# A change to a kernel

A Trainium2 kernel in raw Bass. Each change is traced through the code before it is run; then its result is given, and at the end why.

## The inputs

From the reference program:

~~~python
D_MODEL = 1024
BATCH = 1
SEQ = 512
DEPTH = 1
SSD_EXPAND = 2
D_INNER = SSD_EXPAND * D_MODEL
SSD_HEAD_DIM = 64
SSD_HEADS = D_INNER // SSD_HEAD_DIM
SSD_GROUPS = 8
SSD_STATE = 128
SSD_CONV = 5
SSD_CHUNK = 128
CONV_DIM = D_INNER + 2 * SSD_GROUPS * SSD_STATE
ATTN_HEAD_DIM = 64
ATTN_Q_HEADS = D_MODEL // ATTN_HEAD_DIM
ATTN_KV_HEADS = 4
ATTN_WIDTH = ATTN_Q_HEADS * ATTN_HEAD_DIM
KV_WIDTH = ATTN_KV_HEADS * ATTN_HEAD_DIM
WINDOW = 128
BLOCK = 128
N_BUCKETS = 32
MAX_DISTANCE = 128
D_FF = 4 * D_MODEL
EPS = 1e-6
IN_SPLITS = (D_INNER, CONV_DIM, 2 * SSD_HEADS, ATTN_WIDTH, KV_WIDTH, KV_WIDTH, 2 * D_MODEL)
N_IN = sum(IN_SPLITS)
DEPTH_2 = 2
N_A_LAYERS = DEPTH_2 // 2
N_B_LAYERS = DEPTH_2 - N_A_LAYERS
CHUNK = 128
A_WIDTH = 2 * D_MODEL
A_GROUPS = 8
A_GROUP_CH = A_WIDTH // A_GROUPS
HEAD_DIM = 64
N_Q_HEADS = D_MODEL // HEAD_DIM
N_KV_HEADS = 4
Q_PER_KV = N_Q_HEADS // N_KV_HEADS
B_WIDTH = N_Q_HEADS * HEAD_DIM
KV_WIDTH_2 = N_KV_HEADS * HEAD_DIM
def setup_inputs(seed=0):
    out = dict(first_inputs(seed))
    for name, value in second_inputs(seed + 1).items():
        if name != "x":
            out[name + "_2"] = value
    return out
def setup_inputs(seed=0):
    import zlib
    import numpy as np
    out = dict(_drawn_inputs(seed))
    spreads = {}
    factors = {'attn_sink': 8.0, 'a_ln_g_2': 3.626, 'a_ln_b_2': 8.0}
    for name, (base, spread) in spreads.items():
        noise = np.random.default_rng([zlib.crc32(name.encode()), seed]).standard_normal(out[name].shape)
        drawn = base * np.exp(spread * noise) if base else spread * noise
        out[name] = __import__('jax').numpy.asarray(drawn.astype(out[name].dtype))
    for name, factor in factors.items():
        out[name] = (out[name] * factor).astype(out[name].dtype)
    return out
~~~

## The kernel

This version passes the check below. Parts that the changes do not touch are left out, as marked.

~~~python
from contextlib import ExitStack
import math
import numpy as np
import concourse.bass as bass
from concourse import mybir
F32 = mybir.dt.float32
FR = mybir.dt.float32r
ALU = mybir.AluOpType
ACT = mybir.ActivationFunctionType
AX = mybir.AxisListType
P = 128
TOK = 512
NT = TOK // P
DM = 1024
KT = DM // P
NCOL = 512
# ... lines 17 to 25 left out
P_X0, P_Z, P_KV, P_SSD, P_QG, P_GA, P_AO, P_WO = 0, 2, 12, 13, 17, 21, 23, 25
P_MLP, P_V, P_UZ, P_A2O, P_KV2, P_QZ, P_BO, NPAN = 27, 43, 47, 55, 59, 60, 64, 66
O_X0, O_Z, O_KV, O_SSD, O_QG, O_GA, O_AO, O_WO = 0, 2, 12, 13, 15, 19, 21, 23
O_MLP, O_V, O_UZ, O_A2O, O_KV2, O_QZ, O_BO = 25, 37, 41, 49, 51, 52, 56
# ... lines 30 to 39 left out
class Chain:
    def __init__(self, eng, sem):
        self.eng, self.sem, self.n, self.i, self.n0, self.per = eng, sem, 0, None, 0, 0
# ... lines 43 to 58 left out
def two_blocks(nc, d, out):
    ctx = ExitStack()
    with ctx:
        map_start = (nc.sbuf_base + 31) // 32 * 32
        def at(name, offset, shape, dt=F32):
            return nc.alloc_sbuf_tensor_at(name, shape, dt, offset=map_start + offset)
        def sem(name):
            return ctx.enter_context(nc.semaphore(name))
        KB = 1024
        A0, B0, W0, RAW0, X0, R0, C0 = 0, 32 * KB, 96 * KB, 128 * KB, 144 * KB, 160 * KB, 198 * KB
        a_hi = at("a_hi", A0, [P, KT, TOK], FR)
        a_lo = at("a_lo", A0 + 16 * KB, [P, KT, TOK], FR)
        w_hi = at("w_hi", W0, [P, KT, NCOL], FR)
        w_lo = at("w_lo", W0 + 16 * KB, [P, KT, NCOL], FR)
        raw = at("raw", RAW0, [P, KT, NCOL])
# ... lines 74 to 83 left out
        small = at("small", c_at + 4 * KB + 512, [P, 80])
# ... lines 85 to 144 left out
        junk_q = at("junk_q", R0 + 24 * KB, [P, NCOL])
        f_hi = at("f_hi", B0, [P, 16, TOK], FR)
        f_lo = at("f_lo", B0 + 32 * KB, [P, 16, TOK], FR)
        vv = at("vv", B0 + 32 * KB, [P, NT, DI])
        y2 = at("y2", B0 + 32 * KB, [P, NT, 4, TOK], FR)
        gu = at("gu", R0, [P, NT, NCOL])
        sz2 = at("sz2", R0 + 8 * KB, [P, NT, NCOL])
        ln_g = at("ln_g", R0 + 16 * KB, [P, DI])
        ln_b = at("ln_b", R0 + 24 * KB, [P, DI])
# ... lines 154 to 159 stand in the diff
        rel_dram = nc.dram_tensor("rel_rows", (NQ, P * TOK), F32, kind="Internal").ap()
        raw_landed = [sem(f"raw_landed{q}") for q in range(4)]
        hi_done = sem("hi_done")
        lo_done = sem("lo_done")
        step_done = sem("step_done")
        bank_full = sem("bank_full")
        bank_free = sem("bank_free")
        def one_up(count):
            return count + 1
        def load_quarter(eng, p, q):
# ... lines 170 to 173 left out
            eng.dma_start(raw[:, 2 * q:2 * q + 2, :].rearrange("p k n -> p (k n)"), src) \
               .then_inc(raw_landed[q], 16)
        def make_hi(eng, p, k, first=False):
            if k % 2 == 0:
                eng.wait_ge(raw_landed[k // 2], (p + 1) * 16)
            if not first:
                eng.wait_ge(step_done, (p - 1) * 8 + k + 1)
            eng.activation(w_hi[:, k, :], raw[:, k, :], ACT.Copy).then_inc(hi_done, 1)
        def make_lo(eng, p, k):
# ... lines 183 to 188 stand in the diff
            for m in range(4):
                if first and k == 0 and free_wait:
                    eng.wait_ge(bank_free, (og - 1) * 4 + m + 1)
                if before is not None:
                    before(m)
                c = slice(m * P, m * P + P)
                if feature_major:
                    passes = [(w_hi[:, k, c], act_hi), (w_hi[:, k, c], act_lo), (w_lo[:, k, c], act_hi)]
                else:
                    passes = [(act_hi[:, c], w_hi[:, k, :]), (act_hi[:, c], w_lo[:, k, :]), (act_lo[:, c], w_hi[:, k, :])]
                for n, (lhs, rhs) in enumerate(passes):
                    mm = eng.matmul(mb[m][:, :], lhs, rhs, start=(first and k == 0 and n == 0),
                                    stop=(last and k == KT - 1 and n == 2))
                if m == 3:
                    mm.then_inc(step_done, 1)
                elif last and k == KT - 1:
# ... lines 205 to 212 stand in the diff
                if first and k == 0 and not (feature_major and part[0]):
                    eng.wait_ge(bank_free, (og - 1) * 4 + m + 1)
# ... lines 215 to 224 stand in the diff
                    if end:
                        mm.then_inc(step_done, 1)
                elif last and k == KT - 1 and (end or not feature_major):
                    mm.then_inc(bank_full, 1)
        def wait_full(eng, p, og, m):
            if m < 3:
                eng.wait_ge(bank_full, og * 3 + m + 1)
            else:
                eng.wait_ge(step_done, p * 8 + 8)
# ... lines 234 to 242 left out
        class NormOperand:
            def __init__(self, name, src, outs, tiles=KT, src_col=0, banks=(0, 1)):
                self.src, self.outs, self.tiles, self.src_col, self.banks = src, outs, tiles, src_col, banks
                self.turned, self.hi, self.ready = sem(name + "_turned"), sem(name + "_hi"), sem(name + "_ready")
            def pe(self, eng, ks=None, norm=None):
                for k in ks if ks is not None else range(self.tiles):
                    b = ab[self.banks[k % 2]]
                    if k >= 2:
                        eng.wait_ge(self.ready, (k - 1) * len(self.outs))
                    for m in range(NT):
                        if norm is not None and k == 0:
                            norm.pe_wait(eng, m)
                        c = self.src_col + k * P
                        t = eng.transpose(b[:, m * P:m * P + P], self.src[:, m, c:c + P], ident)
                    t.then_inc(self.turned, 1)
            def act(self, eng, ks=None):
                for k in ks if ks is not None else range(self.tiles):
                    eng.wait_ge(self.turned, k + 1)
                    for gain, hi, lo in self.outs:
                        eng.activation(hi(k), ab[self.banks[k % 2]][:, :], ACT.Copy, scale=gain(k)).then_inc(self.hi, 1)
            def dve(self, eng, ks=None):
                for k in ks if ks is not None else range(self.tiles):
                    eng.wait_ge(self.hi, (k + 1) * len(self.outs))
                    for gain, hi, lo in self.outs:
                        eng.scalar_tensor_tensor(lo(k), ab[self.banks[k % 2]][:, :], gain(k), hi(k).bitcast(F32),
                                                 ALU.mult, ALU.subtract).then_inc(self.ready, 1)
        HALVES = ((0, 1), (2, 3))
        class HalfOperand:
            def __init__(self, name, src, outs, banks=(0, 1)):
                self.src, self.outs, self.banks = src, outs, banks
                self.turned, self.hi, self.ready = sem(name + "_turned"), sem(name + "_hi"), sem(name + "_ready")
            def bank(self, i):
                return ab[self.banks[i % 2]]
            def at(self, i):
                return i % KT, slice(i // KT * 2 * P, i // KT * 2 * P + 2 * P)
            def pe(self, eng, i, norm):
                if i >= 2:
                    eng.wait_ge(self.ready, (i - 1) * len(self.outs))
                for q, m in enumerate(HALVES[i // KT]):
                    if i % KT == 0:
                        norm.pe_wait(eng, m)
                    c = i % KT * P
                    t = eng.transpose(self.bank(i)[:, q * P:q * P + P], self.src[:, m, c:c + P], ident)
                t.then_inc(self.turned, 1)
            def act(self, eng, i):
                k, t = self.at(i)
                eng.wait_ge(self.turned, i + 1)
                for gain, hi, lo in self.outs:
                    eng.activation(hi(k)[:, t], self.bank(i)[:, 0:2 * P], ACT.Copy, scale=gain(k)).then_inc(self.hi, 1)
            def dve(self, eng, i):
                k, t = self.at(i)
                eng.wait_ge(self.hi, (i + 1) * len(self.outs))
                for gain, hi, lo in self.outs:
                    eng.scalar_tensor_tensor(lo(k)[:, t], self.bank(i)[:, 0:2 * P], gain(k), hi(k)[:, t].bitcast(F32),
                                             ALU.mult, ALU.subtract).then_inc(self.ready, 1)
# ... lines 298 to 301 left out
        norm_sq, norm_ms, norm_rs, norm_xn = sem("norm_sq"), sem("norm_ms"), sem("norm_rs"), sem("norm_xn")
        class RowNorm:
            def __init__(self, i, dst, junk_t, s):
                self.i, self.dst, self.junk, self.s = i, dst, junk_t, s
            def act(self, eng, ready):
                for m in range(NT):
                    ready(eng, m)
                    if m:
                        eng.wait_ge(norm_sq, self.i * NT + m)
                    eng.activation(self.junk[:, :], x_res[:, m, :], ACT.Square,
                                   accum_out=small[:, self.s + m:self.s + m + 1]).then_inc(norm_sq, 1)
            def act_one(self, eng, m, ready):
                ready(eng, m)
# ... lines 315 to 332 stand in the diff
                eng.wait_ge(norm_sq, self.i * NT + NT)
                v = small[:, self.s:self.s + NT]
                eng.tensor_scalar(v, v, 1.0 / DM, EPS, ALU.mult, ALU.add).then_inc(norm_ms, 1)
            def pool(self, eng):
                eng.wait_ge(norm_ms, self.i + 1)
                v = small[:, self.s:self.s + NT]
                eng.tensor_tensor(v, v, minus_half.broadcast_to((P, NT)), ALU.pow).then_inc(norm_rs, 1)
            def dve_scale(self, eng):
                eng.wait_ge(norm_rs, self.i + 1)
# ... lines 342 to 346 left out
        minus_half = small[:, 0:1]
        res_sq, res_ms, res_rs, res_new, res_gain = sem("res_sq"), sem("res_ms"), sem("res_rs"), sem("res_new"), sem("res_gain")
        class Residual:
            def __init__(self, i, pan, og, gain_row, s, out_panels=2):
                self.i, self.p, self.og, self.gain_row, self.s, self.np = i, pan, og, gain_row, s, out_panels
            def load_gain(self, eng):
                eng.dma_start(g_row[:, :], row_bcast(d[self.gain_row], 0, DM)).then_inc(res_gain, 16)
            def dve_take(self, eng, n, add=False, og=None, p=None, ms=range(NT)):
                og = self.og + n if og is None else og
                p = self.p + (n + 1) * self.np - 1 if p is None else p
                for m in ms:
                    wait_full(eng, p, og, m)
                    f = fb[:, m, n * NCOL:(n + 1) * NCOL]
                    if add:
                        eng.tensor_tensor(f, f, mb[m][:, :], ALU.add).then_inc(bank_free, 1)
                    else:
                        eng.tensor_copy(f, mb[m][:, :]).then_inc(bank_free, 1)
            def act_sq(self, eng, n, og=None, ms=range(NT)):
                og = self.og + n if og is None else og
                for m in ms:
                    i = n * NT + m
                    eng.wait_ge(bank_free, og * 4 + m + 1)
                    if i:
                        eng.wait_ge(res_sq, self.i * 2 * NT + i)
                    eng.activation(junk_q[:, :], fb[:, m, n * NCOL:(n + 1) * NCOL], ACT.Square,
                                   accum_out=small[:, self.s + i:self.s + i + 1]).then_inc(res_sq, 1)
            def dve_gain(self, eng, ch, n, ms=range(NT)):
                eng.wait_ge(res_gain, 16 * (self.i + 1))
                for m in ms:
# ... lines 376 to 391 stand in the diff
                eng.wait_ge(res_new, self.i * NT + m + 1)
        def row_bcast(ap, off, n):
            return bass.AP(ap.tensor, off, [[0, P], [1, n]])
# ... lines 395 to 426 left out
        def pe_turn(eng, g, part):
            bank = part % 2
            if not (isinstance(g, int) and g == 0 and part < 2):
                eng.wait_ge(aux_free[bank], g * 5 + part // 2)
            eng.wait_ge(silu_done, g * 4 + part + 1)
# ... lines 432 to 471 left out
        class Attention:
            def __init__(self, i, width, o, sink):
                self.b, self.w, self.o, self.sink = 2 * i, width, o, sink
                self.k_hh, self.k_ll = (k_hh0, k_hh1[i]), (k_ll0, k_ll1[i])
                self.q_hl = (q_hl0, q_hl1[i])
            def span(self, c):
                lo = max(c - 1, 0)
# ... lines 479 to 516 left out
            def dve_take_q(self, eng, j):
                for m in range(4):
                    for half in range(2):
                        rows, other = slice(half * HP, half * HP + HP), slice(HP - half * HP, 2 * HP - half * HP)
                        eng.wait_ge(q_hi, j * 8 + (self.b * 8 + 2 * m + half + 1))
                        lo = eng.scalar_tensor_tensor(self.q_hl[half][other, m, :], mb[m][rows, :], 0.125,
                                                      self.q_hl[half][rows, m, :].bitcast(F32), ALU.mult, ALU.subtract)
                    lo.then_inc(bank_free, 1)
            def pe_logits(self, eng, j, t, c, og):
# ... lines 526 to 535 left out
                lo, nb, off = self.span(c)
# ... lines 537 to 541 left out
            def pe_turn_p(self, eng, j, t, c):
                n = j * 32 + (self.b * 32 + t * 4 + c)
                lo, nb, off = self.span(c)
# ... lines 545 to 549 left out
            def pe_values(self, eng, j, t, c):
                half = t // 4
                n = j * 32 + (self.b * 32 + t * 4 + c)
                lo, nb, off = self.span(c)
# ... lines 554 to 563 left out
            def dve_logits(self, eng, j, t):
                for c in range(NT):
                    n = j * 32 + (self.b * 32 + t * 4 + c)
                    lo, nb, off = self.span(c)
# ... lines 568 to 613 left out
            def act_turned(self, eng, j, t, cs=range(NT)):
                for c in cs:
                    n = j * 32 + (self.b * 32 + t * 4 + c)
                    lo, nb, off = self.span(c)
# ... lines 618 to 632 left out
            def dve_out(self, eng, j, t):
# ... lines 634 to 636 left out
                eng.tensor_tensor(o, ab[3][:, 0:NT * HP].rearrange("p (c n) -> p c n", c=NT),
                                  small[:, 56:60].unsqueeze(2).broadcast_to((P, NT, HP)), ALU.mult).then_inc(att_out, 1)
# ... lines 639 to 657 left out
        res1 = Residual(0, P_WO, O_WO, "post_mix", 4, 1)
        norm1 = RowNorm(1, fb, junk, 12)
        op1 = HalfOperand("op1", fb, [to_a(lambda k: col("pre_mlp", k))])
        res2 = Residual(1, 0, 0, "post_mlp", 4, 2)
        norm2 = RowNorm(2, fb, junk, 12)
        op2 = HalfOperand("op2", fb, [to_a(lambda k: col("a_pre", k))])
# ... lines 664 to 723 stand in the diff
        bias_landed = sem("bias_landed")
        bg_landed, g_tanh = sem("bg_landed"), sem("g_tanh")
        ga_tanh, ao_mul = sem("ga_tanh"), sem("ao_mul")
# ... lines 727 to 735 left out
        def ao(k):
            return a_hi[:, k, :], a_lo[:, k, :]
        def bo(k):
# ... lines 739 to 745 left out
        def y23(k):
# ... lines 747 to 771 left out
        def _(pool):
            pool.memset(minus_half, -0.5).then_inc(half_set, 1)
# ... lines 774 to 780 left out
            pool.tensor_tensor(wdt_lo[:, :, :], wdt_raw[:, :, :], wdt_hi[:, :, :].bitcast(F32), ALU.subtract).then_inc(dt_w_lo, 1)
# ... lines 782 to 805 left out
            pool.tensor_tensor(f, f, minus_half.broadcast_to((P, NORMED * NT)), ALU.pow).then_inc(y_rs, 1)
            pool.wait_ge(y_rs, 1)
            for g in range(NORMED):
                norm_group(pool, g)
# ... lines 810 to 820 stand in the diff
            pool.wait_ge(v_ms, 1)
            v = small[:, 60:64]
            pool.tensor_tensor(v, v, minus_half.broadcast_to((P, NT)), ALU.pow).then_inc(v_rs, 1)
# ... lines 824 to 835 stand in the diff
            def hi(p, ks=range(KT), first=False):
                for k in ks:
                    make_hi(act, p, k, first)
# ... lines 839 to 851 left out
            act.activation(wdt_hi[:, :, :], wdt_raw[:, :, :], ACT.Copy).then_inc(dt_w_hi, 1)
# ... lines 853 to 856 left out
            act.activation(dt_t[:, :], ab[2][0:64, :], ACT.Copy).then_inc(dt_act, 1)
            act.wait_ge(dt_dve, 1)
            act.activation(sp_t[2][:, :, :], sp_t[1][:, :, :], ACT.Exp, scale=-1.0).then_inc(dt_act, 1)
# ... lines 860 to 862 left out
            act.activation(cs_sb[:, :, :].rearrange("p c h -> p (c h)"), ab[1][:, 0:256], ACT.Copy).then_inc(dt_act, 1)
# ... lines 864 to 908 left out
            def ssd_act(gp, half):
                g = gp * 2 + half
                last = isinstance(gp, int) and half == 1
# ... lines 912 to 976 left out
            with act.Fori(0, 2) as j:
                act.wait_ge(step_done, 8 * P_QG)
# ... lines 979 to 989 left out
                for m in range(4):
                    act.wait_ge(bank_free, j * 8 + (4 * (O_QG + 1) + m + 1))
                    act.activation(gt[:, m, :], gt[:, m, :], ACT.Tanh, scale=0.5).then_inc(g_tanh, 1)
            for n in range(2):
# ... lines 994 to 1006 left out
                for m in range(4):
                    act.wait_ge(bank_free, 4 * (O_GA + n) + m + 1)
                    c = slice(n * NCOL, (n + 1) * NCOL)
                    act.activation(ga[:, m, c], ga[:, m, c], ACT.Tanh, scale=0.5).then_inc(ga_tanh, 1)
# ... lines 1011 to 1014 left out
                    op_mix.act(act, [k - 3])
            op_mix.act(act, range(4, KT))
            act.wait_ge(op_mix.turned, KT)
# ... lines 1018 to 1028 stand in the diff
                        act.wait_ge(f_ready, one_up(i * 4 + 16 * h))
                        act.activation(relu[:, m, :], mb[m][:, :], ACT.Relu).then_inc(bank_free, 1)
                    make_hi(act, i + (base + 1), 7)
                    for m in range(4):
                        act.wait_ge(f_sq, i * 4 + (16 * h + m + 1))
                        act.activation(f_hi[:, bass.ds(i * 4 + m, 1), :].rearrange("p o t -> p (o t)"), relu[:, m, :], ACT.Copy).then_inc(f_act, 1)
                    for k in range(7):
                        make_hi(act, i + (base + 2), k)
                hi(base + 5, [7])
                hi(base + 6)
                hi(base + 7)
                if h == 1:
# ... lines 1041 to 1053 stand in the diff
                    act.activation(vv[:, m, n * NCOL:(n + 1) * NCOL], mb[m][:, :], ACT.Gelu_apprx_tanh,
                                   accum_out=small[:, 64 + n * 4 + m:65 + n * 4 + m]).then_inc(bank_free, 1)
                hi(P_V + n + 1, [7])
                if n < 3:
                    hi(P_V + n + 2, range(7))
            for k in range(7):
                if k >= 1 and k <= NT:
                    m = k - 1
                    act.wait_ge(*((v_sq, m) if m else (v_mean, 1)))
                    act.activation(junk2[:, :], vv[:, m, :], ACT.Square, bias=small[:, 16 + m:17 + m],
                                   accum_out=small[:, 60 + m:61 + m]).then_inc(v_sq, 1)
# ... lines 1065 to 1075 left out
            def gmlp_act(j):
# ... lines 1077 to 1082 left out
                for k in range(7):
                    make_hi(act, j * 2 + (P_UZ + 3), k)
                    for t in TURN_AT.get(k, ()):
                        act.wait_ge(yt_turned, one_up(j * 4 + t + 1))
                        act.activation(y_dst(j, t, 0), ab[t % 2][:, :], ACT.Copy).then_inc(yt_hi, 1)
# ... lines 1088 to 1090 left out
            gmlp_act(3)
            hi(P_A2O + 1, [7])
            res3.load_gain(act)
# ... lines 1094 to 1102 stand in the diff
            att2.act_v(act)
            with act.Fori(0, 2) as j:
                att2.act_take_k(act, j)
                for k in range(7):
                    make_hi(act, j * 2 + (P_QZ + 1), k)
                att2.act_take_q(act, j, j * 2 + P_QZ, j * 2 + O_QZ)
                make_hi(act, j * 2 + (P_QZ + 1), 7)
                att2.act_heads(act, j, j * 2 + (P_QZ + 2))
                for m in range(4):
                    act.wait_ge(bank_free, j * 8 + (4 * (O_QZ + 1) + m + 1))
                    act.wait_ge(z_gate, one_up(j * 4))
                    act.activation(gt[:, m, :], mix[:, m, bass.ds(j * NCOL, NCOL)], ACT.Tanh, scale=0.5).then_inc(z_tanh, 1)
# ... lines 1115 to 1118 left out
            for n in range(2):
                res4.act_sq(act, n)
        @block.tensor
        def _(pe):
            def panel(p, og, operand, feature_major, ready=None, first=True, last=True, free_wait=True, aux=None, k_off=0):
                for k in range(KT):
                    if ready is not None:
                        pe.wait_ge(*ready(k))
                    h, l = operand(k + k_off)
# ... lines 1128 to 1148 stand in the diff
                op.pe(pe, [0, 1], norm)
                panel(p, og, operand, feature_major, ready=lambda k: (op.ready, (k + 1) * per),
                      aux=lambda k: op.pe(pe, [k + 2]) if k + 2 < KT else None)
# ... lines 1152 to 1154 left out
            for k in range(KT):
                pe.wait_ge(op0.ready, k + 1)
                for n, (l, rr) in enumerate(((wdt_hi, a_hi), (wdt_lo, a_hi), (wdt_hi, a_lo))):
# ... lines 1158 to 1181 left out
            panel(0, 0, ao, True, free_wait=False, aux=dt_under)
# ... lines 1183 to 1194 left out
            def ssd_pe(gp, half):
                g = gp * 2 + half
                last = isinstance(gp, int) and half == 1
# ... lines 1198 to 1214 left out
            def fo(k):
# ... lines 1216 to 1222 left out
            for n in range(2):
                for kp in range(2):
# ... lines 1225 to 1229 left out
                    panel(P_SSD + 2 * n + kp, O_SSD + n, fo, False, ready=lambda k, kp=kp: (op_y.ready, 8 * kp + k + 1),
                          first=(kp == 0), last=(kp == 1), k_off=8 * kp, aux=under)
# ... lines 1232 to 1256 left out
            panel(P_AO, O_AO, bo, False, ready=lambda k: (op_o1.ready, k + 1))
# ... lines 1258 to 1261 left out
                    op_mix.pe(pe, [k - 3])
            panel(P_AO + 1, O_AO + 1, bo, False, aux=turn_mix)
            pe.wait_ge(ao_mul, 8)
# ... lines 1265 to 1275 stand in the diff
                    panel(i + base, i + ob, ao, True)
# ... lines 1277 to 1287 stand in the diff
                def aux(k):
                    if k == 0:
                        pe.wait_ge(v_norm, NT)
# ... lines 1291 to 1307 left out
            with pe.Fori(0, 2) as j:
                panel(j * 2 + (P_UZ + 1), j * 2 + (O_UZ + 1), ao, False)
                panel(j * 2 + (P_UZ + 2), j * 2 + (O_UZ + 2), ao, False, aux=gmlp_under(j))
            panel(P_UZ + 5, O_UZ + 5, ao, False)
            panel(P_UZ + 6, O_UZ + 6, ao, False, aux=gmlp_under(2))
            panel(P_UZ + 7, O_UZ + 7, ao, False)
# ... lines 1314 to 1331 stand in the diff
            norm0.dve_ms(dve)
            norm0.dve_scale(dve)
            dve.wait_ge(par_landed, 16)
            op0.dve(dve)
            t = [x[:, :, :] for x in sp_t]
            bias = par[:, PC["dt_bias"]:PC["dt_bias"] + 64].unsqueeze(1).broadcast_to((P, NT, 64))
# ... lines 1338 to 1354 left out
            dve.tensor_tensor(t[6], ab[0][:, 0:256].rearrange("p (c h) -> p c h", h=64), cs_sb[:, :, :], ALU.subtract).then_inc(dt_dve, 1)
# ... lines 1356 to 1390 left out
            def ssd_group(gp, half):
                g = gp * 2 + half
                last = isinstance(gp, int) and half == 1
# ... lines 1394 to 1533 left out
            for h in range(2):
                base, ob = P_MLP + 8 * h, O_MLP + 6 * h
# ... lines 1536 to 1575 left out
            def y_lo(j):
                for k in range(4):
                    dve.wait_ge(yt_hi, j * 4 + k + 1)
                    dve.tensor_tensor(y_dst(j, k, 1), ab[k % 2][:, :], y_dst(j, k, 0).bitcast(F32), ALU.subtract).then_inc(yt_ready, 1)
# ... lines 1580 to 1590 left out
            dve.wait_ge(step_done, 8 * P_KV2 + 8)
# ... lines 1592 to 1609 left out
                ch.leave(2)
            op_o2.dve(dve)
            res4.dve_take(dve, 0)
# ... lines 1613 to 1621 stand in the diff
    large = 8 + (np.log(np.maximum(n, 1).astype(np.float32) / np.float32(8)) / np.float32(math.log(16)) * np.float32(8)).astype(np.int32)
    bucket = np.where(rel > 0, 16, 0) + np.where(n < 8, n, np.minimum(large, 15))
    hot = np.zeros((33, TOK), np.float32)
# ... lines 1625 to 1730 left out
~~~

## The check

Each version is built for the chip and then run in the instruction-level simulator with its race detector on. The run must end, and the outputs must be finite and agree with the reference within bounds. A version can fail by a data race, a semaphore race, a deadlock, NaN or inf, wrong values, a read of memory that it has not written, or a refusal by the build. The simulator fills memory that was never written with NaN and refuses most reads of bytes that still belong to an earlier tile.

## Change 1, to the kernel above

~~~diff
--- before.py
+++ after.py
@@ -154,6 +154,18 @@
         wsT = at("wsT", R0 + 32 * KB, [P, G, P])
         junk2 = at("junk2", B0, [P, DI])
         ws_cur = at("ws_cur", R0 + 36 * KB, [P, 2, P])
+        class Spare:
+            def __init__(self, name, hi, lo):
+                self.tiles_hi = [at(f"{name}_hi{k}", o, [P, NCOL], FR) for k, o in enumerate(hi)]
+                self.tiles_lo = [at(f"{name}_lo{k}", o, [P, NCOL], FR) for k, o in enumerate(lo)]
+            def hi(self, k):
+                return self.tiles_hi[k][:, :]
+            def lo(self, k):
+                return self.tiles_lo[k][:, :] if k < len(self.tiles_lo) else w_lo[:, k, :]
+        NSP = 6
+        spare1 = Spare("spare1", [B0 + (16 + 2 * k) * KB for k in range(KT)], [B0 + (48 + 2 * k) * KB for k in range(NSP)])
+        spare2 = Spare("spare2", [B0 + 2 * k * KB for k in range(KT)], [B0 + o * KB for o in (34, 36, 38, 42, 44, 46)])
+        spare3 = Spare("spare3", [B0 + o * KB for o in (36, 38, 44, 46, 52, 54, 60, 62)], [R0 + (26 + 2 * k) * KB for k in range(NSP)])
         mb = [ctx.enter_context(nc.psum_tensor(f"main{m}", [P, 512], F32)) for m in range(4)]
         ab = [ctx.enter_context(nc.psum_tensor(f"aux{m}", [P, 512], F32)) for m in range(4)]
         cs_dram = nc.dram_tensor("cs_rows", (2, G, R, TOK), F32, kind="Internal").ap()
@@ -183,6 +195,20 @@
             eng.wait_ge(hi_done, p * 8 + k + 1)
             eng.tensor_tensor(w_lo[:, k, :], raw[:, k, :], w_hi[:, k, :].bitcast(F32),
                               ALU.subtract).then_inc(lo_done, 1)
+        def spare_hi(eng, spare, p, k):
+            if k % 2 == 0:
+                eng.wait_ge(raw_landed[k // 2], (p + 1) * 16)
+            eng.activation(spare.hi(k), raw[:, k, :], ACT.Copy).then_inc(hi_done, 1)
+        def spare_lo(eng, spare, p, k):
+            eng.wait_ge(hi_done, p * 8 + k + 1)
+            if k >= NSP:
+                eng.wait_ge(step_done, (p - 1) * 8 + k + 1)
+            eng.tensor_tensor(spare.lo(k), raw[:, k, :], spare.hi(k).bitcast(F32), ALU.subtract).then_inc(lo_done, 1)
+        def next_hi(eng, p, k):
+            if k % 2 == 0:
+                eng.wait_ge(raw_landed[k // 2], (p + 1) * 16)
+            eng.wait_ge(step_done, (p - 2 if k < NSP else p - 1) * 8 + k + 1)
+            eng.activation(w_hi[:, k, :], raw[:, k, :], ACT.Copy).then_inc(hi_done, 1)
         def main_step(eng, p, k, act_hi, act_lo, feature_major, og, first=True, last=True, free_wait=True,
                       before=None, after=None):
             eng.wait_ge(lo_done, p * 8 + k + 1)
@@ -205,8 +231,10 @@
                     mm.then_inc(bank_full, 1)
                 if after is not None:
                     after(m)
-        def part_step(eng, p, k, act_hi, act_lo, feature_major, og, part, first=True, last=True):
+        def part_step(eng, p, k, act_hi, act_lo, feature_major, og, part, first=True, last=True, spare=None):
             eng.wait_ge(lo_done, p * 8 + k + 1)
+            wh = w_hi[:, k, :] if spare is None else spare.hi(k)
+            wl = w_lo[:, k, :] if spare is None else spare.lo(k)
             t = slice(part[0] * P, part[-1] * P + P)
             end = part[-1] == NT - 1
             for m in range(4) if feature_major else part:
@@ -215,10 +243,10 @@
                 c = slice(m * P, m * P + P)
                 if feature_major:
                     out = mb[m][:, t]
-                    passes = [(w_hi[:, k, c], act_hi[:, t]), (w_hi[:, k, c], act_lo[:, t]), (w_lo[:, k, c], act_hi[:, t])]
+                    passes = [(wh[:, c], act_hi[:, t]), (wh[:, c], act_lo[:, t]), (wl[:, c], act_hi[:, t])]
                 else:
                     out = mb[m][:, :]
-                    passes = [(act_hi[:, c], w_hi[:, k, :]), (act_hi[:, c], w_lo[:, k, :]), (act_lo[:, c], w_hi[:, k, :])]
+                    passes = [(act_hi[:, c], wh), (act_hi[:, c], wl), (act_lo[:, c], wh)]
                 for n, (lhs, rhs) in enumerate(passes):
                     mm = eng.matmul(out, lhs, rhs, start=(first and k == 0 and n == 0), stop=(last and k == KT - 1 and n == 2))
                 if m == 3:
@@ -315,18 +343,16 @@
                 eng.wait_ge(norm_sq, self.i * NT + m)
                 eng.activation(self.junk[:, :], x_res[:, m, :], ACT.Square,
                                accum_out=small[:, self.s + m:self.s + m + 1]).then_inc(norm_sq, 1)
-            def dve_ms_half(self, eng, h):
-                ms = HALVES[h]
-                eng.wait_ge(norm_sq, self.i * NT + ms[-1] + 1)
-                v = small[:, self.s + ms[0]:self.s + ms[-1] + 1]
+            def dve_ms_one(self, eng, m):
+                eng.wait_ge(norm_sq, self.i * NT + m + 1)
+                v = small[:, self.s + m:self.s + m + 1]
                 eng.tensor_scalar(v, v, 1.0, DM * EPS, ALU.mult, ALU.add).then_inc(norm_ms, 1)
-            def pool_half(self, eng, h):
-                ms = HALVES[h]
-                eng.wait_ge(norm_ms, self.i * 2 + h)
-                v = small[:, self.s + ms[0]:self.s + ms[-1] + 1]
-                eng.tensor_tensor(v, v, minus_half.broadcast_to((P, 2)), ALU.pow).then_inc(norm_rs, 1)
+            def pool_one(self, eng, m):
+                eng.wait_ge(norm_ms, self.i * NT - 2 + m)
+                v = small[:, self.s + m:self.s + m + 1]
+                eng.tensor_tensor(v, v, minus_half, ALU.pow).then_inc(norm_rs, 1)
             def dve_scale_one(self, eng, m):
-                eng.wait_ge(norm_rs, self.i * 2 + m // 2)
+                eng.wait_ge(norm_rs, self.i * NT - 2 + m)
                 eng.tensor_scalar(self.dst[:, m, :], x_res[:, m, :], small[:, self.s + m:self.s + m + 1], math.sqrt(DM),
                                   ALU.mult, ALU.mult).then_inc(norm_xn, 1)
             def dve_ms(self, eng):
@@ -376,16 +402,16 @@
                     eng.wait_ge(res_sq, self.i * 2 * NT + n * NT + m + 1)
                     f = fb[:, m, n * NCOL:(n + 1) * NCOL]
                     ch(eng.scalar_tensor_tensor(f, f, math.sqrt(DM), g_row[:, n * NCOL:(n + 1) * NCOL], ALU.mult, ALU.mult))
-            def dve_ms(self, eng, ms):
-                eng.wait_ge(res_sq, self.i * 2 * NT + NT + ms[-1] + 1)
-                v, w = (small[:, self.s + o + ms[0]:self.s + o + ms[-1] + 1] for o in (0, NT))
+            def dve_ms_one(self, eng, m):
+                eng.wait_ge(res_sq, self.i * 2 * NT + NT + m + 1)
+                v, w = (small[:, self.s + o + m:self.s + o + m + 1] for o in (0, NT))
                 eng.scalar_tensor_tensor(v, v, DM * EPS, w, ALU.add, ALU.add).then_inc(res_ms, 1)
-            def pool(self, eng, part, ms):
-                eng.wait_ge(res_ms, self.i * 2 + part + 1)
-                v = small[:, self.s + ms[0]:self.s + ms[-1] + 1]
-                eng.tensor_tensor(v, v, minus_half.broadcast_to((P, len(ms))), ALU.pow).then_inc(res_rs, 1)
-            def dve_add_one(self, eng, m, part):
-                eng.wait_ge(res_rs, self.i * 2 + part + 1)
+            def pool_one(self, eng, m):
+                eng.wait_ge(res_ms, self.i * NT + m + 1)
+                v = small[:, self.s + m:self.s + m + 1]
+                eng.tensor_tensor(v, v, minus_half, ALU.pow).then_inc(res_rs, 1)
+            def dve_add_one(self, eng, m):
+                eng.wait_ge(res_rs, self.i * NT + m + 1)
                 eng.scalar_tensor_tensor(x_res[:, m, :], fb[:, m, :], small[:, self.s + m:self.s + m + 1], x_res[:, m, :],
                                          ALU.mult, ALU.add).then_inc(res_new, 1)
             def wait_new(self, eng, m):
@@ -664,60 +690,83 @@
         res3 = Residual(2, P_A2O, O_A2O, "a_post", 4, 2)
         norm3 = RowNorm(3, fb, junk, 12)
         op3 = HalfOperand("op3", fb, [to_b(lambda k: col("kv_norm", k)), to_a(lambda k: col("b_pre", k))])
-        def act_turn(act, res, norm, op, p, og=None):
-            def next_hi(ks):
-                for k in ks:
-                    make_hi(act, p, k)
-            new = lambda e, m: res.wait_new(e, m)
-            res.act_sq(act, 1, og, HALVES[0])
-            next_hi([4, 5])
-            norm.act_one(act, 0, new)
-            next_hi([6])
-            norm.act_one(act, 1, new)
-            next_hi([7])
-            res.act_sq(act, 1, og, HALVES[1])
-            for i in range(2 * KT):
+        def act_turn(act, res, norm, op, p, spare, og=None):
+            def sq(m):
+                res.act_sq(act, 1, og, [m])
+            def norm_sq_one(m):
+                norm.act_one(act, m, lambda e, m: res.wait_new(e, m))
+            for k in range(NSP):
+                spare_hi(act, spare, p, k)
+            sq(0)
+            for k in range(NSP, KT):
+                spare_hi(act, spare, p, k)
+            norm_sq_one(0)
+            sq(1)
+            norm_sq_one(1)
+            sq(2)
+            op.act(act, 0)
+            op.act(act, 1)
+            norm_sq_one(2)
+            op.act(act, 2)
+            sq(3)
+            op.act(act, 3)
+            op.act(act, 4)
+            norm_sq_one(3)
+            for i in range(5, 2 * KT):
                 op.act(act, i)
-                if i in (2, 3):
-                    norm.act_one(act, i, new)
+                if i >= KT and i < KT + NSP:
+                    next_hi(act, p + 1, i - KT)
         def dve_turn(dve, ch, res, norm, op, **take):
-            res.dve_take(dve, 1, ms=HALVES[0], **take)
-            res.dve_ms(dve, HALVES[0])
-            res.dve_gain(dve, ch, 1, HALVES[0])
-            for m in HALVES[0]:
-                res.dve_add_one(dve, m, 0)
-            res.dve_take(dve, 1, ms=HALVES[1], **take)
-            norm.dve_ms_half(dve, 0)
-            for m in HALVES[0]:
+            def arrive(m):
+                res.dve_take(dve, 1, ms=[m], **take)
+                res.dve_gain(dve, ch, 1, [m])
+            def scale(m):
                 res.wait_new(dve, m)
                 norm.dve_scale_one(dve, m)
+            arrive(0)
+            res.dve_ms_one(dve, 0)
+            res.dve_add_one(dve, 0)
+            arrive(1)
+            norm.dve_ms_one(dve, 0)
+            res.dve_ms_one(dve, 1)
+            scale(0)
+            res.dve_add_one(dve, 1)
+            arrive(2)
+            norm.dve_ms_one(dve, 1)
+            res.dve_ms_one(dve, 2)
+            scale(1)
+            res.dve_add_one(dve, 2)
             op.dve(dve, 0)
             op.dve(dve, 1)
-            res.dve_ms(dve, HALVES[1])
-            res.dve_gain(dve, ch, 1, HALVES[1])
+            arrive(3)
             op.dve(dve, 2)
-            res.dve_add_one(dve, 2, 1)
+            norm.dve_ms_one(dve, 2)
+            res.dve_ms_one(dve, 3)
+            scale(2)
             op.dve(dve, 3)
-            res.dve_add_one(dve, 3, 1)
+            res.dve_add_one(dve, 3)
             op.dve(dve, 4)
             op.dve(dve, 5)
-            norm.dve_ms_half(dve, 1)
-            for m in HALVES[1]:
-                res.wait_new(dve, m)
-                norm.dve_scale_one(dve, m)
-                op.dve(dve, m + 4)
-            for i in range(KT, 2 * KT):
+            norm.dve_ms_one(dve, 3)
+            op.dve(dve, 6)
+            scale(3)
+            for i in range(7, 2 * KT):
                 op.dve(dve, i)
-        def pool_turn(pool, res, norm, p):
+        def pool_turn(pool, res, norm, p, spare):
             for k in range(4):
-                make_lo(pool, p, k)
-            res.pool(pool, 0, HALVES[0])
-            make_lo(pool, p, 4)
-            norm.pool_half(pool, 0)
-            for k in range(5, KT):
-                make_lo(pool, p, k)
-            res.pool(pool, 1, HALVES[1])
-            norm.pool_half(pool, 1)
+                spare_lo(pool, spare, p, k)
+            res.pool_one(pool, 0)
+            for k in range(4, NSP):
+                spare_lo(pool, spare, p, k)
+            norm.pool_one(pool, 0)
+            res.pool_one(pool, 1)
+            norm.pool_one(pool, 1)
+            res.pool_one(pool, 2)
+            norm.pool_one(pool, 2)
+            spare_lo(pool, spare, p, 6)
+            res.pool_one(pool, 3)
+            spare_lo(pool, spare, p, 7)
+            norm.pool_one(pool, 3)
         op_o2 = NormOperand("op_o2", o2, [to_a(half_k)])
         res4 = Residual(3, P_BO, O_BO, "b_post", 4, 1)
         x_again = sem("x_again")
@@ -810,11 +859,11 @@
             f = ssq[:, NORMED * NT:G * NT]
             pool.wait_ge(y_ms, 2)
             pool.tensor_tensor(f, f, minus_half.broadcast_to((P, (G - NORMED) * NT)), ALU.pow).then_inc(y_rs, 1)
-            for res, norm, p0, p1 in ((res1, norm1, P_SSD + 1, P_MLP), (res2, norm2, P_MLP + 1, P_V)):
+            for res, norm, p0, p1, spare in ((res1, norm1, P_SSD + 1, P_MLP, spare1), (res2, norm2, P_MLP + 1, P_V, spare2)):
                 with pool.Fori(p0, p1) as p:
                     for k in range(KT):
                         make_lo(pool, p, k)
-                pool_turn(pool, res, norm, p1)
+                pool_turn(pool, res, norm, p1, spare)
             with pool.Fori(P_V + 1, P_UZ + 1) as p:
                 for k in range(KT):
                     make_lo(pool, p, k)
@@ -824,12 +873,12 @@
             with pool.Fori(P_UZ + 1, P_KV2) as p:
                 for k in range(KT):
                     make_lo(pool, p, k)
-            pool_turn(pool, res3, norm3, P_KV2)
+            pool_turn(pool, res3, norm3, P_KV2, spare3)
             with pool.Fori(P_KV2 + 1, NPAN) as p:
                 for k in range(KT):
                     make_lo(pool, p, k)
             for m in range(NT):
-                res4.pool(pool, m, [m])
+                res4.pool_one(pool, m)
         @block.scalar
         def _(act):
             ch = Chain(act, act_chain)
@@ -1018,11 +1067,10 @@
             res1.load_gain(act)
             hi(P_WO + 1)
             res1.act_sq(act, 0)
-            hi(P_WO + 2, range(4))
-            act_turn(act, res1, norm1, op1, P_WO + 2)
+            act_turn(act, res1, norm1, op1, P_WO + 2, spare1)
             for h in range(2):
                 base, ob = P_MLP + 8 * h, O_MLP + 6 * h
-                hi(base + 1, range(7))
+                hi(base + 1, range(7) if h else [6])
                 with act.Fori(0, 4) as i:
                     for m in range(4):
                         wait_full(act, i + base, i + ob, m)
@@ -1041,13 +1089,14 @@
                     res1.wait_new(act, NT - 1)
                     res2.load_gain(act)
                     res2.act_sq(act, 0, O_MLP + 10)
-                hi(base + 8, range(KT if h == 0 else 4))
-            act_turn(act, res2, norm2, op2, P_MLP + 16, O_MLP + 11)
+                if h == 0:
+                    hi(base + 8)
+            act_turn(act, res2, norm2, op2, P_MLP + 16, spare2, O_MLP + 11)
             act.wait_ge(op2.turned, 2 * KT)
             load(ln_g[:, :], row_bcast(d["ln_g"], 0, DI), ln_landed)
             load(ln_b[:, :], row_bcast(d["ln_b"], 0, DI), ln_landed)
             load(wsT[:, :, :].rearrange("p g t -> p (g t)"), d["w_s_t"], ws_landed)
-            hi(P_V + 1, range(7))
+            hi(P_V + 1, [6])
             for n in range(4):
                 for m in range(4):
                     wait_full(act, P_V + n, O_V + n, m)
@@ -1094,9 +1143,8 @@
             hi(P_A2O + 2)
             hi(P_A2O + 3)
             res3.act_sq(act, 0)
-            hi(P_A2O + 4, range(4))
-            act_turn(act, res3, norm3, op3, P_A2O + 4)
-            hi(P_KV2 + 1)
+            act_turn(act, res3, norm3, op3, P_A2O + 4, spare3)
+            hi(P_KV2 + 1, [6, 7])
             act.wait_ge(step_done, 8 * P_KV2 + 8)
             load(dist[:, :], d["dist"], dist_landed)
             att2.act_take_kv(act, P_KV2, O_KV2)
@@ -1128,21 +1176,19 @@
                     main_step(pe, p, k, h, l, feature_major, og, first, last, free_wait)
                     if aux is not None:
                         aux(k)
-            def tail_panel(p, og, operand, parts, first=True, k_off=0):
-                for k in range(4):
-                    h, l = operand(k + k_off)
-                    main_step(pe, p, k, h, l, False, og, first, True)
-                for part in parts:
-                    for k in range(4, KT):
+            def tail_panel(p, og, operand, first=True, k_off=0, turn=None):
+                for m in range(NT):
+                    for k in range(KT):
                         h, l = operand(k + k_off)
-                        part_step(pe, p, k, h, l, False, og, part, first, True)
-            def head_panel(op, norm, p, og, operand, feature_major):
-                op.pe(pe, 0, norm)
-                op.pe(pe, 1, norm)
+                        part_step(pe, p, k, h, l, False, og, (m,), first, True)
+                        if turn is not None and m == 3 and k in (5, 6):
+                            op, norm = turn
+                            op.pe(pe, k - 5, norm)
+            def head_panel(op, norm, p, og, operand, feature_major, spare):
                 for i in range(2 * KT):
-                    pe.wait_ge(op.ready, (i + 1) * len(op.outs))
+                    pe.wait_ge(op.ready, i * len(op.outs) + 1)
                     h, l = operand(i % KT)
-                    part_step(pe, p, i % KT, h, l, feature_major, og, HALVES[i // KT])
+                    part_step(pe, p, i % KT, h, l, feature_major, og, HALVES[i // KT], spare=spare)
                     if i + 2 < 2 * KT:
                         op.pe(pe, i + 2, norm)
             def turned_panel(op, p, og, operand, feature_major, per=1, norm=None):
@@ -1265,11 +1311,11 @@
             op_mix.pe(pe, [4, 5])
             panel(P_WO, O_WO, ao, False, ready=lambda k: (op_mix.ready, k + 1),
                   aux=lambda k: op_mix.pe(pe, [k + 6]) if k < 2 else None)
-            tail_panel(P_WO + 1, O_WO + 1, ao, HALVES)
+            tail_panel(P_WO + 1, O_WO + 1, ao, turn=(op1, norm1))
             for h in range(2):
                 base, ob = P_MLP + 8 * h, O_MLP + 6 * h
                 if h == 0:
-                    head_panel(op1, norm1, base, ob, ao, True)
+                    head_panel(op1, norm1, base, ob, ao, True, spare1)
                 else:
                     panel(base, ob, ao, True)
                 with pe.Fori(1, 4) as i:
@@ -1277,11 +1323,11 @@
                 for n in range(2):
                     for kp in range(2):
                         if (h, n, kp) == (1, 1, 1):
-                            tail_panel(base + 7, ob + 5, fo, HALVES, first=False, k_off=8)
+                            tail_panel(base + 7, ob + 5, fo, first=False, k_off=8, turn=(op2, norm2))
                             break
                         panel(base + 4 + 2 * n + kp, ob + 4 + n, fo, False, first=(kp == 0), last=(kp == 1), k_off=8 * kp,
                               ready=(lambda k, h=h, kp=kp: (f_ready, one_up(16 * h + 8 * kp + k + 1))))
-            head_panel(op2, norm2, P_V, O_V, ao, False)
+            head_panel(op2, norm2, P_V, O_V, ao, False, spare2)
             with pe.Fori(1, 5) as n:
                 panel(n + P_V, n + O_V, ao, False)
             def gmlp_under(j):
@@ -1314,18 +1360,19 @@
             for n in range(2):
                 for kp in range(2):
                     if (n, kp) == (1, 1):
-                        tail_panel(P_A2O + 3, O_A2O + 1, y23, HALVES, first=False)
+                        tail_panel(P_A2O + 3, O_A2O + 1, y23, first=False, turn=(op3, norm3))
                         break
                     panel(P_A2O + 2 * n + kp, O_A2O + n, y23 if kp else bo, False, first=(kp == 0), last=(kp == 1),
                           ready=(lambda k, kp=kp: (yt_ready, one_up(8 * kp + k + 1))), aux=gmlp_under(3) if (n, kp) == (0, 0) else None)
-            head_panel(op3, norm3, P_KV2, O_KV2, bo, True)
+            head_panel(op3, norm3, P_KV2, O_KV2, bo, True, spare3)
+            pe.wait_ge(op3.ready, 4 * KT)
             att2.pe_turn_v(pe, O_KV2)
             with pe.Fori(0, 2) as j:
                 attention(att2, ao, j, j * 2 + P_QZ, j * 2 + O_QZ)
             pe.wait_ge(z_gate, one_up(2 * NT))
             pe.wait_ge(step_done, 8 * P_BO)
             turned_panel(op_o2, P_BO, O_BO, ao, False)
-            tail_panel(P_BO + 1, O_BO + 1, ao, [(m,) for m in range(NT)])
+            tail_panel(P_BO + 1, O_BO + 1, ao)
         @block.vector
         def _(dve):
             ch = Chain(dve, dve_chain)
@@ -1613,9 +1660,9 @@
             res4.dve_gain(dve, ch, 0)
             for m in range(NT):
                 res4.dve_take(dve, 1, ms=[m])
-                res4.dve_ms(dve, [m])
                 res4.dve_gain(dve, ch, 1, [m])
-                res4.dve_add_one(dve, m, m)
+                res4.dve_ms_one(dve, m)
+                res4.dve_add_one(dve, m)
 def rel_onehot():
     rel = np.arange(TOK) - 255
     n = np.abs(rel)
~~~

### Trace

1. Hunks in order.
 - `Spare`: 2 KB tiles over B0 and R0, with `NSP = 6`.
 - `spare_hi`, `spare_lo`, `next_hi`: new writers of weights; they raise `hi_done` and `lo_done`.
 - `part_step`: weights from a spare.
 - `RowNorm` and `Residual`: statistics per token tile instead of per half; counts on `norm_ms`, `norm_rs`, `res_ms`, `res_rs`.
 - `act_turn`, `dve_turn`, `pool_turn`: reordered.
 - Pool body: spare arguments, `res4.pool_one`.
 - Act body: trimmed `hi(...)` calls.
 - PE: `tail_panel` goes bank by bank with two transposes inside it; `head_panel` waits for `i * len(op.outs) + 1`; one added wait on `op3.ready`.
 - DVE: `res4` runs gain before ms.

2. Statistic counts. `norm0` uses the whole-tile form, one increment each on `norm_ms` and `norm_rs`. Norm 1 tile m is then increment m+2, and `self.i * NT - 2 + m` gives 2+m. For i=2 it gives 6+m (1+4+m+1), for i=3 10+m. `Residual` has i from 0 to 3, four increments each, so `self.i * NT + m + 1` fits, `res4` included. `tensor_tensor(v, v, minus_half, ALU.pow)` has three [P,1] SBUF operands on GpSimd, which is legal.

3. Count of `hi_done`. Panel 27 gets eight from `spare_hi`. Panel 28 gets k=0..5 from `next_hi` (i=8..13), k=6 from `hi(base + 1, ... [6])`, and k=7 from the loop's `make_hi(act, i + (base + 1), 7)`. Panel 44 gets 0..5, `hi(P_V + 1, [6])`, then `[7]` at n=0. Panel 60 gets 0..5, then `[6, 7]`. Each panel totals eight, in order. For h=1 the `range(7)` stays, and `hi(base + 8)` remains for h=0 only, so 43 is not converted twice.

4. Is `w_hi` overwritten early by `next_hi`? For p=28, k=0 it waits for `step_done` 26*8+1, i.e. the tail panel's step 0. Panel 27 reads `spare.hi`, so panel 26 is the last reader. In the bank-by-bank tail, `step_done` rises only at m==3, after banks 0..2 have run all k, and matmuls complete in program order. `make_lo` for 28 follows this `hi_done`. For k=6,7 panel 27 does read `w_lo`; `make_hi` there waits on 27*8+k+1, reached only in the second half because of `if end`. That closes it.

5. spare1 against B0. Act runs `hi(P_WO + 1)` first, which waits through step 8 of P_WO, so earlier PE reads are finished. The later occupants are `f_hi` and `f_lo` tiles 8 and up, first written at i=2, after `wait_full` on panels 27 to 29. What `mix` and the SSD buffers occupy is in lines left out.

6. spare2. `hi` covers `f_hi` tiles 0..7 and `lo` covers `f_lo` tiles 1,2,3,5,6,7. The tail for base+7 uses `k_off=8`, so it reads tiles 8..15. Panel 41 read 0..7, and act passed `hi(base + 7)`, whose k=7 waits for all of panel 41. `vv` column 0 lands at B0+32, 40, 48, 56 while panel 43 may still run; the lo list skips 32 and 40. Column 1 (34, 42, ...) waits for panel 44. No byte is shared in time.

7. spare3. `hi` takes columns 2 and 3 of `y2`'s [NT, 4] layout. Does the tail still read those through `y23`? `spare_hi` has no wait on panel 58. The body of `y23` and of `y_dst` is left out, so this cannot be decided here; the choice of exactly columns 2 and 3 suggests that they are free, with one quarter of y elsewhere. `lo` is R0+26..38 KB, above `junk_q` (24 to 26) and inside R0's 38 KB. `ln_b`, `wsT` and `ws_cur` there belong to the gmlp, whose outputs panel 56 onward awaits through `yt_ready`.

8. Early operand writes: `op.act(0)` now runs while the tail's bank 3 is still in progress. Op1 writes `a_hi[:, k, 0:256]`, and the tail P_WO+1 reads `ao`. The remaining part m=3 reads `act_hi[:, c]` with c=384..512, so the bytes are disjoint; parts 0 and 1 completed before the transpose that raised `turned`. Elements 8..15 (256..512) are transposed only after the tail. For op2 the tail reads `fo`, not a. For op3 the same column argument holds wherever `y23` keeps tokens.

9. Deadlock at the turn, by hand.
 - PE at m=3, k=5 needs scale(0) and scale(1). Scale(1) needs arrive(2), whose gain needs act `sq(2)`; act issues that before `op.act(0)`. Pool norm 1 precedes res 2. Good.
 - Act `op.act(0)`, `op.act(1)` need turned 1 and 2, both in the tail. DVE `op.dve(0)`, `op.dve(1)` follow, then arrive(3) frees bank 3.
 - Head i=0 is feature-major and needs all four `bank_free`; the take of m=3 gives the last. Then `op.pe(2)` frees `op.act(2)`, then `sq(3)`, which lets arrive(3)'s gain finish.
 - Middle: `op.act(4)` needs pe(4), after head i=2, with ready 3 from `op.dve(2)`; that stands after arrive(3). `norm_sq_one(3)` needs add(3), after `op.dve(3)`; act(3) is earlier. Pool reaches res 3 after `spare_lo` 6, whose step 7 of the tail is done.
 - Last: pe(8) needs scale(3), which follows `op.dve(6)`; pe(6) comes after head i=4 and needs only dve(4). Pool norm 3 comes after lo 7, which waits on the tail. No cycle.

10. `head_panel` with two outs: element i's first `lo` is increment 2i+1, and `bo` is the first out (`kv_norm`). `op.pe(i + 2)` still waits for `(i+1)*len` before reusing an aux bank. Attention reads `ao`; `pe.wait_ge(op3.ready, 4 * KT)` is 32 = 16*2. Covered.

11. PSUM in the tail: each bank runs its own group; with first=False it adds onto panel 41's or 57's sum in the same bank. DVE reads bank m while PE writes bank m+1, and aux transposes use other banks. `bank_full` counts three, in order m=0,1,2. Every first write waits for `bank_free`.

12. Same-engine order on DVE: gain, then `dve_ms_one`, then the wait on `res_rs` before the add. The ms now follows the gain in the stream, so the pool's answer comes after both. Scale waits on `wait_new` before rewriting `fb`. The take-to-gain edge goes through `res_sq`.

13. Weighing. Counts, wait cycles and live ranges close wherever the lines are printed. The riskiest access is `spare_hi` into spare3 over `y2` columns 2 and 3 during the tail, a possible data race that only unprinted lines could confirm. The risky access that does close is the early `op.act(0)` into `a_hi`, closed by `c = slice(m * P, m * P + P)` against `[:, t]`. The expectation is a pass, with a data race as the next likeliest end.

Verdict before the run: it passes the check (chance of passing: 73 in 100).

### Result

The version passed the check. It also gave the right result on a Trainium2 chip.

## Why change 1 passed

A near version failed with a data race:

~~~text
PsumBankConflict: PSUM bank conflict (core 0): PE WRITE(aux1) and the earlier DVE READ(aux1) both use PSUM bank 5, partitions 0-31, and nothing orders them: the earlier instruction is DVE instruction #1086 and engine PE is only synchronized with DVE instructions through #1085.
[cut]
~~~

From that version to this one:

~~~diff
--- before.py
+++ after.py
@@ -1366,4 +1366,5 @@
                           ready=(lambda k, kp=kp: (yt_ready, one_up(8 * kp + k + 1))), aux=gmlp_under(3) if (n, kp) == (0, 0) else None)
             head_panel(op3, norm3, P_KV2, O_KV2, bo, True, spare3)
+            pe.wait_ge(op3.ready, 4 * KT)
             att2.pe_turn_v(pe, O_KV2)
             with pe.Fori(0, 2) as j:
~~~

The version holds because every use that `op3` makes of its aux banks is finished before the tensor engine reuses them. This is the place where the near version broke. `head_panel` now waits for `i * len(op.outs) + 1`. `op3` has two outs, so its last element, i=15, waits for 31, while `dve` raises `ready` to 32. Increment 32 belongs to the second out's `scalar_tensor_tensor`, which reads `self.bank(15)`, aux1.

The kernel before the change waited for `(i + 1) * len(op.outs)`, which is 32, and so covered that read. `op1` and `op2` have one out, so for them both formulas give i+1.

The near version lacks `pe.wait_ge(op3.ready, 4 * KT)`. Its message names a PE WRITE and a DVE READ of aux1, with PE synchronized only through #1085 and the read being #1086. That fits increments 31 and 32. The write is likely in `att2.pe_turn_v`, the next call, whose body is left out. The added line waits for 4*8 = 32.

The rule comes from the message, and the Trainium skill's PSUM page agrees: two engines may not touch one bank and quadrant at once, reads included, and the hardware does not arbitrate. The near version on a chip: not run.

The trace in hindsight. Step 10 decided it: it found the two outs, the weakened wait and the 32. It justified the added wait only by "Attention reads `ao`", and missed the pending DVE read of aux1, so the main risk was closed for an incomplete reason. Step 13 ranked spare3 as riskiest instead.

Step 9 is false in "Head i=0 is feature-major" as a general statement: `head_panel(op2, norm2, P_V, O_V, ao, False, spare2)` is not, and its first half waits for banks 0 and 1 only. The absence of a cycle stands.

Step 7, on `y23` and `y_dst`, step 8, on op3's columns, and step 10, on `bo` as the first out, rested on left-out lines. The pass shows no race there in the simulator.

To carry over. When a per-element wait is loosened from all of an element's increments to its first, check the last element: count which reads of its PSUM bank remain unawaited before the next code on that engine writes the bank.
